# A change to a kernel

A Trainium2 kernel in raw Bass. Each change is traced through the code before it is run; then its result is given, and at the end why.

## The inputs

From the reference program:

~~~python
D_MODEL = 1024
BATCH = 1
SEQ = 256
DEPTH = 2
CHUNK = 64
N_MIXERS = 3
ALPHA = (2.0 * DEPTH) ** 0.25
BETA = (8.0 * DEPTH) ** -0.25
LN_EPS = 1e-5
RMS_EPS = 1e-6
SC_WIDTH = 3
MLA_HEADS = 8
QK_NOPE = 128
QK_ROPE = 64
V_HEAD = 128
Q_LORA = 3 * D_MODEL // 8
KV_LORA = D_MODEL // 4
ROPE_THETA = 10000.0
Q_BLOCK = 128
CONF_WIDTH = 31
D_FF = 4 * D_MODEL
N_A = len(range(0, DEPTH, N_MIXERS))
N_B = len(range(1, DEPTH, N_MIXERS))
N_C = len(range(2, DEPTH, N_MIXERS))
N_A_LAYERS = DEPTH // 2
N_B_LAYERS = DEPTH - N_A_LAYERS
EPS = 1e-6
D_RNN = D_MODEL
RG_HEADS = 4
RG_BLOCK = D_RNN // RG_HEADS
CONV_W = 4
RG_C = 8.0
HEAD_DIM = 128
N_HEADS = D_MODEL // HEAD_DIM
D_ATT = N_HEADS * HEAD_DIM
MOBA_BLOCK = 256
MOBA_TOPK = 3
Q_CHUNK = 16
NEG_INF = -1e30
_drawn_inputs = setup_inputs
def setup_inputs(seed=0):
    out = dict(first_inputs(seed))
    for name, value in second_inputs(seed + 1).items():
        if name != "x":
            out[name + "_2"] = value
    return out
def setup_inputs(seed=0):
    import zlib
    import numpy as np
    out = dict(_drawn_inputs(seed))
    spreads = {}
    factors = {'mla_g_q': 8.0,
     'mla_g_kv': 8.0,
     'mla_w_uk': 2.856,
     'norm_g_2': 8.0,
     'rg_conv_b_2': 7.553,
     'rg_b_a_2': 8.0,
     'rg_b_x_2': 8.0,
     'kv_norm_g_2': 8.0,
     'kv_mod_b_2': 8.0,
     'final_norm_g_2': 2.82}
    for name, (base, spread) in spreads.items():
        noise = np.random.default_rng([zlib.crc32(name.encode()), seed]).standard_normal(out[name].shape)
        drawn = base * np.exp(spread * noise) if base else spread * noise
        out[name] = jnp.asarray(drawn.astype(out[name].dtype))
    for name, factor in factors.items():
        out[name] = (out[name] * factor).astype(out[name].dtype)
    return out
~~~

## The kernel

This version passes the check below. Parts that the changes do not touch are left out, as marked.

~~~python
from contextlib import ExitStack
import concourse.bass as bass
import numpy as np
from concourse import mybir
F32 = mybir.dt.float32
F32R = mybir.dt.float32r
ALU = mybir.AluOpType
ACT = mybir.ActivationFunctionType
AXX = mybir.AxisListType.X
P = 128
SEQ, D, D_FF = 256, 1024, 4096
TB = SEQ // P
KT = D // P
HEADS = 8
NOPE, ROPE = 128, 64
Q_LORA, KV_LORA = 384, 256
QT, CT = Q_LORA // P, KV_LORA // P
# ... lines 18 to 34 left out
GROUPS = {"sc": MXG, "ff0": FFG, "mla": MXG, "ff1": FFG, "rg": MXG, "mo": MXG}
TAIL = {"sc": 3, "ff0": 3, "mla": 3, "ff1": 3, "rg": 3, "mo": 3}
def piece_table():
    t = []
    def add(phase, kind, n, cols=PIECE):
# ... lines 40 to 64 left out
    ff("ff1")
# ... lines 66 to 83 left out
def carries_mod(phase, kind, g):
    if phase == "sc":
        return kind == "B" and g in (1, 2)
    return phase in ("ff0", "ff1") and (kind == "up" and g >= 2 or kind == "down" and g == FFG - 1)
def stream_table():
    t, m = [], 0
    for n, (key, _) in enumerate(PIECES):
        t.append(("w", n))
        if carries_mod(*key):
            t.append(("mod", m))
            m += 1
    return t
STREAM = stream_table()
AT = {item: n for n, item in enumerate(STREAM)}
WIDTH = [COLS[n] if kind == "w" else PIECE for kind, n in STREAM]
GATE_FIRST = (0, MXG - 1)
def unit_table():
# ... lines 101 to 121 left out
    t.extend(("ff1", g) for g in range(FFG))
# ... lines 123 to 133 left out
NORMS = ("init", "ln0", "ln1", "ln2", "rs1", "rs2kv")
TR = {key: n for n, key in enumerate((name, b, q) for name in NORMS for b in range(TB) for q in range(2))}
SCALED = ("rs1", "rs2kv")
PARTS = {name: 4 if name in SCALED else 2 for name in NORMS}
# ... lines 138 to 158 left out
SQUARES = {"rs1": 2 * TB, "rs2": 2 * TB, "rs3": TB + len(LAST)}
ROOTS = {"ln0": TB, "ln1": TB, "latent": 2 * TB, "ln2": TB, "ln3": 2 * TB, "rs2": TB, "rs3": TB}
HIDDEN = {"sc": MXG, "ff0": FFG, "ff1": FFG, "rg": MXG}
SIGNALS = {
    "relu": {"ff0": FFG, "ff1": FFG},
    "hidden_high": HIDDEN,
    "hidden_low": {p: n - FILL * (p in ("ff0", "ff1")) for p, n in HIDDEN.items()},
    "token_hidden": {"ff0": FILL, "ff1": FILL},
    "turned": {"ff0": FILL, "ff1": FILL},
# ... lines 168 to 171 left out
    "z_ready": {"rs1": 2 * TB, "rs2": 2 * TB},
    "xT_high": {p: TB * PARTS[p] for p in NORMS},
    "xT_low": {p: TB * PARTS[p] for p in NORMS},
    "staged_0": {p: 2 * TB for p in SCALED},
# ... lines 176 to 184 left out
def nth(signal, phase, i=0):
    count = 0
    if signal == "rstd_ready":
        phase, i = {"ln3": ("ln3", 2 * i), "rs1": ("ln3", 2 * i + 1)}.get(phase, (phase, i))
    for p, n in SIGNALS[signal].items():
        if p == phase:
            return count + i + 1
        count += n
    raise KeyError((signal, phase))
COL_WIDTHS = {"mod_b": 2 * NMOD, "norm_g0": KT, "norm_g1": KT, "kv_g": KT,
# ... lines 195 to 201 left out
MOD = {name: KT * n for n, name in enumerate(["shift0", "scale0", "gate0", "shift1", "scale1", "gate1",
                                              "kv_shift", "kv_scale"])}
def build(nc, weights, gates_in, x_in, cols_in, consts_in, rows_in, out):
    with ExitStack() as ctx:
        def sb(name, shape, dt=F32):
            return ctx.enter_context(nc.sbuf_tensor(name, shape, dt))
# ... lines 208 to 214 left out
        stage = sb("stage", [P, 2, 512])
        rows = sb("rows", [P, 2, D])
        consts = sb("consts", [P, 2 * P + 2 * SEQ])
        ones = sb("ones", [P, P])
# ... lines 219 to 230 left out
        kT_f, area_f = flat(kT), flat(area)
        c_row, c_half = kT_f[:, 1024:], area_f[:, 1024:]
# ... lines 233 to 243 left out
        def col(name, n=0):
            return cols[:, COL[name] + n:COL[name] + n + 1]
        def colrange(name, n=KT, start=0):
            return cols[:, COL[name] + start:COL[name] + start + n]
        def mcol(name, n):
            return modcol[:, MOD[name] + n:MOD[name] + n + 1]
        def mrange(name):
            return modcol[:, MOD[name]:MOD[name] + KT]
        Y = [[ctx.enter_context(nc.psum_tensor(f"Y{b}{h}", [P, 512], F32)) for h in range(2)] for b in range(TB)]
        bank = [ctx.enter_context(nc.psum_tensor(f"bank{n}", [P, 512], F32)) for n in range(PBANKS)]
        modulation = {"rs1": (lambda kt: A0[:, kt:kt + 1], lambda kt: mcol("shift0", kt)),
                      "rs2kv": (lambda kt: AK[:, kt:kt + 1], lambda kt: mcol("kv_shift", kt)),
                      "rs2": (lambda kt: A1[:, kt:kt + 1], lambda kt: mcol("shift1", kt))}
        def tok(b):
            return slice(b * P, (b + 1) * P)
        def sem(name):
            return ctx.enter_context(nc.semaphore(name))
        raw_in = [sem(f"raw_in{n}") for n in range(RAW)]
        half_high, half_low = sem("half_high"), sem("half_low")
        w_high_ready = sem("w_high_ready")
        raw_done = sem("raw_done")
        product = sem("product")
        transposed = sem("transposed")
        summed = sem("summed")
        evacuated = [sem(f"evacuated{n}") for n in range(PBANKS)]
        latent = sem("latent")
        c_in, c_tanh, mod_ready = sem("c_in"), sem("c_tanh"), sem("mod_ready")
        S = {name: sem(name) for name in SIGNALS}
        relu, hidden_high, hidden_low = S["relu"], S["hidden_high"], S["hidden_low"]
        x_in_done = [sem(f"x_in_done{b}") for b in range(TB)]
        part_in = [sem(f"part_in{n}") for n in range(3)]
        ident_in_done, consts_in_done, cols_in_done = sem("ident_in_done"), sem("consts_in_done"), sem("cols_in_done")
        gain_in, shift_in, key_turn_in = sem("gain_in"), sem("shift_in"), sem("key_turn_in")
        ones_ready, lam_exp_in, lam_exp = sem("ones_ready"), sem("lam_exp_in"), sem("lam_exp")
        prm_ready, columns_ready = sem("prm_ready"), sem("columns_ready")
        kpe_ready, lora_ready, lora_high, lora_low, rope_ready = sem("kpe_ready"), sem("lora_ready"), sem("lora_high"), sem("lora_low"), sem("rope_ready")
        crossed_ready, scored = sem("crossed_ready"), sem("scored")
        u_ready, conv_ready = sem("u_ready"), sem("conv_ready")
        gates_in_done = [sem(f"gates_in_done{n}") for n in range(2)]
        gate_tanh, decay_ready, ratio_ready, root_ready = sem("gate_tanh"), sem("decay_ready"), sem("ratio_ready"), sem("root_ready")
        square_ready, rg_hidden = sem("square_ready"), sem("rg_hidden")
# ... lines 285 to 290 stand in the diff
            return bank[UN[key] % PBANKS]
        def last_bank(c0, c1, unit):
            return unit("last")[:, 0:c1 - c0] if c1 == D else Y[1][c0 // 512][:, 0:c1 - c0]
        def await_product(eng, *key):
            eng.wait_ge(product, UN[key] + 1)
        def u_bank(g):
            return Y[g // 2][g % 2]
        def await_evacuated(eng, *key):
            eng.wait_ge(evacuated[UN[key] % PBANKS], UN[key] // PBANKS + 1)
        def evacuates(*key):
            return evacuated[UN[key] % PBANKS]
        def await_transposed(eng, *key):
            eng.wait_ge(transposed, TR[key] + 1)
        def await_piece_used(eng, n):
            phase, kind, i = PIECES[n][0]
# ... lines 306 to 319 left out
        area_v = area_f.rearrange("p (b n) -> p b n", b=TB)
# ... lines 321 to 325 left out
        def score_tile(phase, h, b):
            if phase == "mla":
                return bank_of(phase, "S", h)[:, 0:P] if b == 0 else Y[1][h % 2][:, 0:SEQ]
# ... lines 329 to 331 left out
        def nth_score(phase, h, b):
            pair = (h - h % GT, h - h % GT + 1)
            return nth("row_max", phase, TB * pair[0] + score_order(phase, pair).index((h, b)))
# ... lines 335 to 340 left out
        def _(sp):
# ... lines 342 to 353 left out
            for s, (kind, n) in enumerate(STREAM):
                if s >= RAW:
                    sp.wait_ge(raw_done, s - RAW + 1)
# ... lines 357 to 366 left out
                which = {("sc", "down", 0): 0, ("ff0", "up", 8): 1, ("ff1", "up", 0): 2, ("ff1", "up", 8): 3}.get(key)
# ... lines 368 to 370 left out
                if key == ("rg", "u", 3):
                    await_transposed(sp, "rs1", TB - 1, 1)
# ... lines 373 to 398 left out
        def _(pe):
# ... lines 400 to 409 left out
            def await_piece(n):
                pe.wait_ge(raw_done, AT["w", n] + 1)
            def await_xT(phase, b, kt):
                tiles_of_part = KT // PARTS[phase]
                if kt % tiles_of_part == 0:
                    pe.wait_ge(S["xT_low"], nth("xT_low", phase, PARTS[phase] * b + kt // tiles_of_part))
            def await_high(phase, b, kt):
                tiles_of_part = KT // PARTS[phase]
                if kt % tiles_of_part == 0:
                    pe.wait_ge(S["xT_high"], nth("xT_high", phase, PARTS[phase] * b + kt // tiles_of_part))
# ... lines 420 to 473 left out
            def up_block(dst, n, b, fresh, part=range(KT)):
                step = KT // PARTS[fresh]
# ... lines 476 to 479 left out
            def pair_block(dst, phase, b, fresh):
# ... lines 481 to 485 left out
                step = KT // PARTS[fresh]
# ... lines 487 to 496 left out
            def turn_pair(phase, b):
                pe.wait_ge(S["token_hidden"], nth("token_hidden", phase, b))
# ... lines 499 to 502 left out
            def turn(phase, g):
                pe.wait_ge(S["token_hidden"], nth("token_hidden", phase, g))
# ... lines 505 to 526 left out
            def down(phase, g, b, th=hT_h, tl=hT_l, inside=lambda: None):
# ... lines 528 to 531 left out
                if th is hT_h:
                    t0 = hslot(phase, g)
                    if phase in ("ff0", "ff1") and g < FILL:
                        await_evacuated(pe, phase, b if g < 2 else g)
                    else:
                        pe.wait_ge(hidden_low, nth("hidden_low", phase, g - FILL * (phase in ("ff0", "ff1"))))
# ... lines 538 to 544 left out
                for t in range(GT):
# ... lines 546 to 549 left out
                    dst = [Y[b][h][:, 0:c1 - c0] for h, (c0, c1) in enumerate(cuts)]
# ... lines 551 to 563 left out
            def transposes(name, src, signal=None, blocks=range(TB), z_name=None):
                for b in blocks:
                    for q in range(2):
                        if signal:
                            pe.wait_ge(S[signal], nth(signal, name, 2 * b + q))
                        if z_name:
                            pe.wait_ge(S["z_ready"], nth("z_ready", z_name, 2 * b + (1 if (z_name, b) == ("rs1", 1) else q)))
                        for i in range(4):
                            kt = 4 * q + i
                            last = nc.tensor.transpose(Y[b][q][:, i * P:(i + 1) * P], src[:, b, kt * P:(kt + 1) * P], ident)
# ... lines 574 to 591 left out
            def gate_row(layer, n):
                dst = open_unit("gate", layer, n)
                pe.wait_ge(columns_ready, 2 * layer + n + 1)
                repeated = area_f if layer == 0 else rows[:, 1, :]
                in_order("gate", layer, n)
                for i in range(4):
                    t = 4 * n + i
                    last = nc.tensor.transpose(dst[:, i * P:(i + 1) * P], repeated[:, t * P:(t + 1) * P], ident)
                last.then_inc(product, 1)
# ... lines 601 to 659 left out
            def keep_busy(dst, rhs, times):
                for _ in range(times):
                    mm(dst[:, 0:rhs.shape[-1]], ones[:, :], rhs, start=True, stop=True)
            idle_bank = bank[PBANKS - 1]
            pe.wait_ge(ones_ready, 1)
            keep_busy(idle_bank, ones[:, :], 10)
# ... lines 666 to 669 left out
            keep_busy(idle_bank, ones[:, :], 5)
# ... lines 671 to 678 left out
            def latent_kv(b):
# ... lines 680 to 683 left out
                token_major(Y[b][1][:, 0:KV_LORA], i, KT, KV_LORA, 0, KV_LORA, b, xT_h, xT_l, True, True).then_inc(latent, 1)
            def latent_q(b, n):
                i, width = PI["mla", "dq", n], Q_LORA + ROPE
                await_piece(i)
                last = token_major(Y[b][0][:, 0:width], i, KT // 2, width, 0, width, b, xT_h[:, 4 * n:4 * n + 4, :],
# ... lines 689 to 743 left out
            def await_q(g):
                await_evacuated(pe, "mla", "qn", g)
                if g == 0:
                    await_evacuated(pe, "mla", "kpe")
            attention("mla", project, await_q)
            tail("mla", xT_h, xT_l, lambda: transposes("ln2", x, "x_ready", [0]))
            feed_forward("ff1", "ln2")
            pe.wait_ge(ones_ready, 1)
            def turn_input(g):
                await_evacuated(pe, "rg", "u", g)
                for t in range(GT):
                    for b in range(TB):
                        last = nc.tensor.transpose(u_bank(g)[:, t * SEQ + b * P:t * SEQ + (b + 1) * P],
                                                   buf_a[:, g, b * SEQ + t * P:b * SEQ + (t + 1) * P], ident)
# ... lines 758 to 763 stand in the diff
                    high_tokens(inputs[g], PI["rg", "u", g], 0, "rs1", range(kt, kt + 2))
# ... lines 765 to 772 stand in the diff
            up_block(inputs[1], PI["rg", "u", 1], 1, "rs1", quarter[0])
            turn_input(0)
            up_block(inputs[1], PI["rg", "u", 1], 1, "rs1", quarter[1]).then_inc(product, 1)
            def input_tile(g, t, part=range(KT)):
                n = PI["rg", "u", g]
                await_piece(n)
                dst = u_bank(g)[:, t * SEQ:(t + 1) * SEQ]
                for kt in part:
                    c = (t * KT + kt) * P
                    high, low = w_high[:, n % RING, c:c + P], w_low[:, n % RING, c:c + P]
                    mm(dst, high, xT_h[:, kt, :], start=kt == 0, stop=False)
                    mm(dst, high, xT_l[:, kt, :], start=False, stop=False)
                    last = mm(dst, low, xT_h[:, kt, :], start=False, stop=kt == KT - 1)
                return last
            def gate_product(kind, g):
# ... lines 788 to 816 left out
            def moba_values(b, n, between=lambda: None):
                dst = open_unit("mo", "v", b, n)
                for i in range(2):
# ... lines 820 to 823 left out
                    for pair in (range(4 * i, 4 * i + 2), range(4 * i + 2, 4 * i + 4)):
                        for kt in pair:
# ... lines 826 to 829 left out
                        for kt in pair:
# ... lines 831 to 838 left out
            for n in range(2):
                gate_row(1, n)
# ... lines 841 to 888 left out
        def _(pool):
# ... lines 890 to 893 left out
                pool.wait_ge(pool_chain, chain[0])
            nc.gpsimd.memset(ones[:, :], 1.0).then_inc(ones_ready, 1)
            link(nc.gpsimd.memset(minus_half, -0.5))
            def roots(*names, blocks=range(TB)):
                for b, name in [(b, name) for b in blocks for name in names]:
                    if name in SQUARES:
                        pool.wait_ge(S["squares"], nth("squares", name, 2 * b + 1))
                        link(nc.gpsimd.tensor_scalar(ve[:, b:b + 1], ssum[:, 2 * b:2 * b + 1], ssum[:, 2 * b + 1:2 * b + 2],
                                                     RMS_EPS * D, ALU.add, ALU.add))
                        nc.gpsimd.tensor_tensor(rstd[:, b:b + 1], ve[:, b:b + 1], minus_half[:, 0:1], ALU.pow)\
                            .then_inc(S["rstd_ready"], 1)
                    else:
                        pool.wait_ge(S["var_ready"], nth("var_ready", name, b))
                        root(slice(b, b + 1), mv[:, b, 1:2], LN_EPS)
            def root(n, src, epsilon):
# ... lines 909 to 914 stand in the diff
                    t = 4 * n + i
                    last = nc.gpsimd.tensor_scalar(dst[:, t * P:(t + 1) * P], ones[:, :], mcol(f"gate{layer}", t), None, ALU.mult)
                last.then_inc(columns_ready, 1)
            pool.wait_ge(ident_in_done, 16)
            roots("ln0")
            roots("ln1")
            for b in range(TB):
                for i in range(2):
                    n = TB * i + b
                    pool.wait_ge(S["var_ready"], nth("var_ready", "latent", 2 * b + i))
                    root(slice(n, n + 1), msq[:, n:n + 1], RMS_EPS)
            roots("ln2")
            def first_low(name, part):
                pool.wait_ge(S["xT_high"], nth("xT_high", name, part))
                pool.wait_ge(S["xT_low"], nth("xT_low", name, part) - 1)
                q, c = part // 2, part % 2 * 2 * P
                nc.gpsimd.tensor_tensor(xT_l[:, 2 * part:2 * part + 2, tok(0)],
# ... lines 932 to 946 stand in the diff
            roots("rs2", blocks=[0])
            for part in (1, 2, 3):
                first_low("rs2kv", part)
            roots("rs2", blocks=[1])
            roots("rs3", blocks=[0])
            pool.wait_ge(S["squares"], nth("squares", "rs3", 3))
            link(nc.gpsimd.tensor_scalar(last_sums[:, 0:1], ssum[:, 2:3], ssum[:, 3:4], RMS_EPS * D, ALU.add, ALU.add))
            pool.wait_ge(S["squares"], nth("squares", "rs3", 4))
            link(nc.gpsimd.tensor_scalar(ve[:, 1:2], last_sums[:, 1:2], last_sums[:, 0:1], 0.0, ALU.add, ALU.add))
            nc.gpsimd.tensor_tensor(rstd[:, 1:2], ve[:, 1:2], minus_half[:, 0:1], ALU.pow).then_inc(S["rstd_ready"], 1)
        @block.scalar
        def _(act):
            done = [0]
            act.dma_start(touch[:, 0, :], weights[0:P * 512].rearrange("(p n) -> p n", p=P)[:, 0:16]).then_inc(touched, 16)
            act.dma_start(touch[:, 1, :], x_in[P:2 * P, 0:16]).then_inc(touched, 16)
# ... lines 962 to 964 left out
            def split_ahead(key, ahead=AHEAD):
                while done[0] < len(PIECES) and done[0] <= PI[key] + ahead:
                    n = done[0]
                    s = AT["w", n]
# ... lines 969 to 990 left out
            def norm_transposed(name, blocks=range(TB)):
                for b in blocks:
                    for q in range(2):
                        await_transposed(act, name, b, q)
                        src = Y[b][q][:, :].rearrange("p (t s) -> p t s", t=4)
# ... lines 996 to 1008 left out
            def stage_two(b, q, pair, gain, shift):
                for i in (2 * pair, 2 * pair + 1):
                    last = nc.scalar.activation(stage[:, q, i * P:(i + 1) * P], Y[b][q][:, i * P:(i + 1) * P],
                                                ACT.Identity, scale=gain(4 * q + i), bias=shift(4 * q + i))
                last.then_inc(S[f"staged_{q}"], 1)
            def staged_high(name, b, q, pair):
                act.wait_ge(S[f"staged_{q}"], nth(f"staged_{q}", name, 2 * b + pair))
                t0 = 4 * q + 2 * pair
                nc.scalar.copy(xT_h[:, t0:t0 + 2, tok(b)], stage[:, q, 2 * pair * P:(2 * pair + 2) * P].rearrange("p (t s) -> p t s", t=2))\
                    .then_inc(S["xT_high"], 1)
            def scaled_transposed(name, b, gain, shift):
                await_transposed(act, name, b, 0)
                earlier = nth("xT_low", name, PARTS[name] * b) - 1
                if earlier > 0:
                    act.wait_ge(S["xT_low"], earlier)
                for pair in range(2):
                    stage_two(b, 0, pair, gain, shift)
                    staged_high(name, b, 0, pair)
                for pair in range(2):
                    staged_high(name, b, 1, pair)
            def scaled_alone(name, b, gain, shift):
                for q in range(2):
                    await_transposed(act, name, b, q)
                    for pair in range(2):
                        stage_two(b, q, pair, gain, shift)
                        staged_high(name, b, q, pair)
            def queries_high(b):
                gain, shift = modulation["rs2"]
                act.wait_ge(S["xT_low"], nth("xT_low", "rs2kv", PARTS["rs2kv"] * TB - 1))
                for i in range(4):
                    last = nc.scalar.activation(stage[:, b, i * P:(i + 1) * P], Y[b][0][:, i * P:(i + 1) * P],
                                                ACT.Identity, scale=gain(i), bias=shift(i))
                last.then_inc(S["staged_0"], 1)
                act.wait_ge(S["staged_0"], len(SCALED) * 2 * TB + b + 1)
                nc.scalar.copy(hT_h[:, 0:4, tok(b)], stage[:, b, :].rearrange("p (t s) -> p t s", t=4)).then_inc(S["queries_high"], 1)
                act.wait_ge(S["queries_staged"], b + 1)
                nc.scalar.copy(hT_h[:, 4:6, tok(b)], buf_a[:, b, 0:2 * P].rearrange("p (t s) -> p t s", t=2)).then_inc(S["queries_high"], 1)
            def feed_forward(phase):
                for g in range(FFG):
# ... lines 1048 to 1050 left out
                    if g >= 2:
                        if g - 2 < FILL:
                            act.wait_ge(S["token_hidden"], nth("token_hidden", phase, g - 2))
# ... lines 1054 to 1063 left out
            def exponentials(phase, heads):
# ... lines 1065 to 1067 left out
                for h, b in order:
                    act.wait_ge(S["row_max"], nth_score(phase, h, b if phase == "mla" else TB - 1))
                    keys, c = (b + 1) * P, TB * (h % 2) + b
                    last = nc.scalar.activation(buf_a[:, h % 2, b * SEQ:b * SEQ + keys], score_tile(phase, h, b),
                                                ACT.Exp, bias=nmx[:, c:c + 1], accum_out=rsum[:, c:c + 1])
                    if (h, b) == [pair for pair in order if pair[0] == h][-1]:
# ... lines 1074 to 1081 left out
            def outputs_high(phase, heads):
                for h in heads:
# ... lines 1084 to 1088 left out
                    src = bank_of(phase, "O", h)[:, 0:SEQ] if phase == "mla" else stage[:, h % 2, 0:SEQ]
                    nc.scalar.copy(th[:, t, :], src).then_inc(S["o_high"], 1)
            def tanh_of_c(n):
                act.wait_ge(c_in, 16 * n)
                nc.scalar.activation(c_half, c_row, ACT.Tanh, scale=0.5).then_inc(c_tanh, 1)
            norm_transposed("init", [0])
            await_transposed(act, "init", 1, 0)
            nc.scalar.copy(xT_h[:, 0:4, tok(1)], Y[1][0][:, :].rearrange("p (t s) -> p t s", t=4)).then_inc(S["xT_high"], 1)
            part_high(0, 0, 0, 512)
            await_transposed(act, "init", 1, 1)
            nc.scalar.copy(xT_h[:, 4:8, tok(1)], Y[1][1][:, :].rearrange("p (t s) -> p t s", t=4)).then_inc(S["xT_high"], 1)
# ... lines 1100 to 1115 left out
            nc.scalar.activation(prm[:, 7, :], prm[:, 6, :], ACT.Exp, scale=-1.0).then_inc(lam_exp, 1)
# ... lines 1117 to 1123 left out
            def latent_high(kind, b):
                await_evacuated(act, "mla", kind, b)
                t0, kts, src = (QT, CT, buf_b[:, 1, b * CT * P:(b + 1) * CT * P]) if kind == "tkv" else (0, QT, stage[:, b, 0:QT * P])
# ... lines 1127 to 1167 left out
                    nc.scalar.mul(q_all[:, GT * g:GT * (g + 1), :], bank_of("mla", "qn", g)[:, :].rearrange("p (t s) -> p t s", t=2),
                                  float(NOPE + ROPE) ** -0.5).then_inc(evacuates("mla", "qn", g), 1)
                    if g == 0:
                        latent_values(1)
                if g:
                    outputs_high("mla", heads)
                split_ahead(("mla", "q", 3), g)
            tanh_of_c(2)
            split_ahead(("mla", "down", MXG - 1), FILL)
            norm_transposed("ln2")
            feed_forward("ff1")
            split_ahead(("ff1", "down", FFG - 1), 4)
            rms_squares("rs1", "ln3", 0)
            rms_scale("rs1", 0)
            act.wait_ge(prm_ready, 1)
# ... lines 1183 to 1189 stand in the diff
                for t in range(GT):
                    kt = GT * i + t
                    last = nc.scalar.activation(area_f[:, n * 512 + t * SEQ:n * 512 + (t + 1) * SEQ],
                                                bank_of("rg", kind, i)[:, t * SEQ:(t + 1) * SEQ], ACT.Tanh,
                                                scale=0.5, bias=half_bias[:, kt:kt + 1])
                last.then_inc(evacuates("rg", kind, i), 1)
            def gate_copied(n):
                await_product(act, "gate", 0, n)
                nc.scalar.copy(rows[:, 0, n * 512:(n + 1) * 512], bank_of("gate", 0, n)[:, :]).then_inc(evacuates("gate", 0, n), 1)
            def input_copied(g):
                await_product(act, "rg", "u", g)
                nc.scalar.copy(buf_a[:, g, :], bank_of("rg", "u", g)[:, :]).then_inc(evacuates("rg", "u", g), 1)
            act.wait_ge(S["x_ready"], nth("x_ready", "ln3", 2 * TB - 1))
            for n in range(2):
# ... lines 1204 to 1208 left out
            def output_gate(i):
# ... lines 1210 to 1212 left out
                nc.scalar.activation(thg, bank_of("rg", "g", i)[:, :], ACT.Tanh, scale=0.5).then_inc(gate_tanh, 1)
            for i in range(MXG):
# ... lines 1215 to 1220 left out
                for t in range(GT):
                    kt = GT * i + t
                    c4, src = C4[:, kt:kt + 1], area_f[:, t * SEQ:(t + 1) * SEQ]
                    nc.scalar.activation(stage[:, 0, t * SEQ:(t + 1) * SEQ], src, ACT.Exp, scale=c4, bias=c4)
                    last = nc.scalar.activation(area_f[:, 1024 + t * SEQ:1024 + (t + 1) * SEQ], src, ACT.Tanh, scale=c4, bias=c4)
                last.then_inc(decay_ready, 1)
                act.wait_ge(decay_ready, i + 1)
                nc.scalar.activation(area_f[:, 1536:2048], stage[:, 0, :], ACT.Square).then_inc(square_ready, 1)
                gate_tanhs(i, 1, "x", HBX)
                act.wait_ge(ratio_ready, i + 1)
                nc.scalar.activation(area_f[:, 1024:1536], stage[:, 1, :], ACT.Sqrt, scale=-0.25).then_inc(root_ready, 1)
# ... lines 1232 to 1243 left out
            scaled_transposed("rs2kv", 0, *modulation["rs2kv"])
# ... lines 1245 to 1250 left out
            scaled_transposed("rs2kv", 1, *modulation["rs2kv"])
# ... lines 1252 to 1268 left out
            for g in range(MXG + 1):
# ... lines 1270 to 1272 left out
                if g < MXG:
# ... lines 1274 to 1286 left out
                    nc.scalar.activation(stage[:, :, SEQ:], bank_of("mo", "g", g)[:, :].rearrange("p (t s) -> p t s", t=2),
                                         ACT.Tanh, scale=0.5).then_inc(gate_tanh, 1)
# ... lines 1289 to 1307 left out
        def _(dve):
            chain = [0]
            done = [0]
            tt, ts, stt = nc.vector.tensor_tensor, nc.vector.tensor_scalar, nc.vector.scalar_tensor_tensor
# ... lines 1312 to 1320 left out
            def split_ahead(key, ahead=AHEAD, mods=0):
                stop = AT["w", min(PI[key] + ahead, len(PIECES) - 1)] + mods
                assert all(kind == "mod" for kind, _ in STREAM[stop - mods + 1:stop + 1])
                while done[0] <= stop:
# ... lines 1325 to 1327 left out
                    if kind == "w":
# ... lines 1329 to 1332 left out
                        tt(w_low[:, n % RING, start:COLS[n]], slot[:, start:COLS[n]], f32(w_high[:, n % RING, start:COLS[n]]),
                           ALU.subtract).then_inc(raw_done, 1)
                    else:
# ... lines 1336 to 1340 left out
                        last.then_inc(raw_done, 1)
# ... lines 1342 to 1362 left out
            def layer_norm_sums(name, phase, b):
                dve.wait_ge(summed, DN[phase, GROUPS[phase] - 1, b] + 1)
                residual = [marked(stt(out=Y[b][h][:, :], in0=x[:, b, h * 512:(h + 1) * 512], scalar=ALPHA,
                                       in1=Y[b][h][:, :], op0=ALU.mult, op1=ALU.add)) for h in range(2)]
                for h in range(2):
                    dve.wait_ge(dve_chain, residual[h])
                    last = nc.vector.bn_stats(stats[:, b, 6 * h:6 * h + 6], Y[b][h][:, :])
# ... lines 1370 to 1372 left out
            def layer_norm_apply(name, b, between=lambda: None):
                n = int(name[2])
                dve.wait_ge(gain_in, 16 * (n + 1))
                centred = [marked(stt(out=Y[b][h][:, :], in0=Y[b][h][:, :], scalar=mv[:, b, 0:1],
# ... lines 1377 to 1380 left out
                for h in range(2):
                    dve.wait_ge(dve_chain, centred[h])
                    stt(out=x[:, b, h * 512:(h + 1) * 512], in0=Y[b][h][:, :], scalar=rstd[:, b:b + 1],
                        in1=rows[:, 1, h * 512:(h + 1) * 512], op0=ALU.mult, op1=ALU.add).then_inc(S["x_ready"], 1)
            def gated_residual(phase, layer, b):
# ... lines 1386 to 1391 left out
                for h in range(2):
                    gated.append(marked(stt(out=Y[b][h][:, :], in0=Y[b][h][:, :], scalar=1.0,
                                            in1=gate[:, h * 512:(h + 1) * 512], op0=ALU.mult, op1=ALU.mult)))
                for h in range(2):
                    cut = slice(h * 512, (h + 1) * 512)
                    dve.wait_ge(dve_chain, gated[h])
                    stt(out=x[:, b, cut], in0=x[:, b, cut], scalar=1.0, in1=Y[b][h][:, :],
                        op0=ALU.mult, op1=ALU.add).then_inc(S["x_ready"], 1)
            def staged_low(name, b, part):
                dve.wait_ge(S["xT_high"], nth("xT_high", name, PARTS[name] * b + part))
                q, c = part // 2, part % 2 * 2 * P
                tt(xT_l[:, 2 * part:2 * part + 2, tok(b)], stage[:, q, c:c + 2 * P].rearrange("p (t s) -> p t s", t=2),
                   f32(xT_h[:, 2 * part:2 * part + 2, tok(b)]), ALU.subtract).then_inc(S["xT_low"], 1)
            def split_transposed(name, b, gain, shift, parts=range(4)):
                await_transposed(dve, name, b, 1)
                for pair in range(2):
                    for i in (2 * pair, 2 * pair + 1):
                        last = ts(stage[:, 1, i * P:(i + 1) * P], Y[b][1][:, i * P:(i + 1) * P], gain(4 + i), shift(4 + i),
                                  ALU.mult, ALU.add)
                    last.then_inc(S["staged_1"], 1)
                    if pair in parts:
                        staged_low(name, b, pair)
                for part in (2, 3):
                    if part in parts:
                        staged_low(name, b, part)
                if parts == range(4):
                    dve.wait_ge(S["xT_low"], nth("xT_low", name, PARTS[name] * b + 3))
            def low_transposed(name, b):
                for q in range(2):
                    dve.wait_ge(S["xT_high"], nth("xT_high", name, 2 * b + q))
# ... lines 1422 to 1427 stand in the diff
                    last = stt(out=dst, in0=mrange(scale), scalar=1.0, in1=colrange(gain), op0=ALU.add, op1=ALU.mult)
                link(last)
                ts(prm[:, 0:3, :], prm[:, 0:3, :], float(D) ** 0.5, None, ALU.mult).then_inc(prm_ready, 1)
                dve.wait_ge(prm_ready, 1)
            def layer_norms(name, phase, before, between, after):
                last_piece = (phase, "down", GROUPS[phase] - 1)
                split_ahead(last_piece, before)
                layer_norm_sums(name, phase, 0)
                layer_norm_apply(name, 0)
                split_ahead(last_piece, between)
                low_transposed(name, 0)
                layer_norm_sums(name, phase, 1)
                layer_norm_apply(name, 1)
                if callable(after):
                    after()
# ... lines 1443 to 1445 left out
            def feed_forward(phase):
                for g in range(FFG):
# ... lines 1448 to 1454 left out
                    squared.then_inc(S["token_hidden"] if g < FILL else evacuates(phase, g), 1)
# ... lines 1456 to 1463 left out
            def softmax(phase, heads):
# ... lines 1465 to 1476 left out
                for h in heads:
# ... lines 1478 to 1480 left out
                    for b in range(TB):
                        p = buf_a[:, h % 2, b * SEQ:b * SEQ + (b + 1) * P]
                        ts(p, p, rinv[:, c + b:c + b + 1], None, ALU.mult).then_inc(S["probs"], 1)
            def outputs_low(phase, heads):
                for h in heads if phase == "mo" else ():
                    await_product(dve, phase, "O", h)
                    stt(out=stage[:, h % 2, 0:SEQ], in0=bank_of(phase, "O", h)[:, 0:SEQ], scalar=0.5, in1=o_gate(h),
                        op0=ALU.mult, op1=ALU.mult).then_inc(evacuates(phase, "O", h), 1)
                for h in heads:
# ... lines 1490 to 1494 left out
                    else:
                        tt(tl[:, t, :], stage[:, h % 2, 0:SEQ], f32(th[:, t, :]), ALU.subtract).then_inc(S["o_low"], 1)
            low_transposed("init", 0)
            for q in range(2):
                dve.wait_ge(S["xT_high"], nth("xT_high", "init", 2 + q))
                tt(xT_l[:, 4 * q:4 * q + 4, tok(1)], Y[1][q][:, :].rearrange("p (t s) -> p t s", t=4),
                   f32(xT_h[:, 4 * q:4 * q + 4, tok(1)]), ALU.subtract).then_inc(S["xT_low"], 1)
# ... lines 1502 to 1506 left out
            def softplus_of_lambda():
                lam, r2, s, d, poly, s2 = colrange("lam"), prm[:, 8, :], prm[:, 9, :], prm[:, 10, :], prm[:, 11, :], prm[:, 5, :]
                ts(HBA, colrange("rg_ba"), 0.5, None, ALU.mult)
                link(ts(HBX, colrange("rg_bx"), 0.5, None, ALU.mult))
                dve.wait_ge(lam_exp, 1)
                e = prm[:, 7, :]
                link(ts(d, e, 2.0, None, ALU.add))
# ... lines 1514 to 1516 left out
                link(ts(poly, s2, 1.0 / 15, None, ALU.mult))
# ... lines 1518 to 1520 left out
                link(ts(r2, r2, -2.0 * RG_C / 4, None, ALU.mult))
# ... lines 1522 to 1525 left out
            link(ts(r2, lam, -1.0, 0.0, ALU.mult, ALU.max))
            link(ts(prm[:, 7, :], lam, 0.0, None, ALU.max))
            tt(prm[:, 6, :], prm[:, 7, :], r2, ALU.add).then_inc(lam_exp_in, 1)
            ch = area_f[:, 0:GT * (SEQ + 2)].rearrange("p (t s) -> p t s", t=GT)
            conv = area_f[:, 1024:1536].rearrange("p (t s) -> p t s", t=GT)
            link(nc.vector.memset(ch[:, :, 0:2], 0.0))
            for g in range(MXG):
# ... lines 1533 to 1540 left out
                for t in range(GT):
                    last = ts(conv[:, t, :], ch[:, t, 2:2 + SEQ], col("sc_w", 2 * KT + GT * g + t), None, ALU.mult)
                link(last)
                for k in (1, 0):
                    for t in range(GT):
                        last = stt(out=conv[:, t, :], in0=ch[:, t, k:k + SEQ], scalar=col("sc_w", k * KT + GT * g + t),
# ... lines 1547 to 1550 left out
                tt(buf_b[:, g % 2, :], bank_of("sc", "B", g)[:, :], area_f[:, 1024:1536], ALU.mult).then_inc(evacuates("sc", "B", g), 1)
# ... lines 1552 to 1556 left out
            def latent_squares(i, b):
                n, src = TB * i + b, Y[b][0][:, 0:Q_LORA] if i else Y[b][1][:, 0:KV_LORA]
# ... lines 1559 to 1563 left out
            def latent_normed(i, b):
                n, src = TB * i + b, Y[b][0][:, 0:Q_LORA] if i else Y[b][1][:, 0:KV_LORA]
                await_rstd("latent", 2 * b + i)
                ts((cqn if i else ckvn)[:, b, :], src, rstd[:, n:n + 1], None, ALU.mult).then_inc(lora_ready, 1)
            def latent_gained(i, b):
                kts, gain, unit = (QT, "g_q", ("mla", "tq", b)) if i else (CT, "g_kv", ("mla", "tkv", b))
                dst = stage[:, b, 0:QT * P] if i else buf_b[:, 1, b * CT * P:(b + 1) * CT * P]
                await_product(dve, *unit)
                for kt in range(kts):
                    last = ts(dst[:, kt * P:(kt + 1) * P], bank_of(*unit)[:, kt * P:(kt + 1) * P], col(gain, kt), None, ALU.mult)
                last.then_inc(evacuates(*unit), 1)
            def latent_low(i, b):
                dve.wait_ge(lora_high, 2 * b + i + 1)
                t0, kts, src = (0, QT, stage[:, b, 0:QT * P]) if i else (QT, CT, buf_b[:, 1, b * CT * P:(b + 1) * CT * P])
                tt(hT_l[:, t0:t0 + kts, tok(b)], src.rearrange("p (t s) -> p t s", t=kts), f32(hT_h[:, t0:t0 + kts, tok(b)]),
                   ALU.subtract).then_inc(lora_low, 1)
            def rope_key(b):
                k, half = Y[b][0][:, Q_LORA:Q_LORA + ROPE], ROPE // 2
# ... lines 1582 to 1592 left out
            def rope(g):
# ... lines 1594 to 1596 left out
                scale = float(NOPE + ROPE) ** -0.5
                stt(out=area[:, 5, :], in0=src[:, 0:SEQ], scalar=scale, in1=cosT, op0=ALU.mult, op1=ALU.mult).then_inc(evacuates(*key), 1)
                link(stt(out=area[:, 6, :], in0=area[:, 7, :], scalar=scale, in1=sinT, op0=ALU.mult, op1=ALU.mult))
# ... lines 1600 to 1626 left out
                        dve.wait_ge(rope_ready, g)
                    rope(g)
                split_ahead(("mla", "q", 2), g)
                if g:
                    outputs_low("mla", heads)
            layer_norms("ln2", "mla", 2, FILL, FILL)
            silu_of_c(2)
            feed_forward("ff1")
            split_ahead(("ff1", "down", FFG - 1), 3)
            layer_norm_sums("ln3", "ff1", 0)
            layer_norm_apply("ln3", 0)
            modulation_parameters()
            layer_norm_sums("ln3", "ff1", 1)
            layer_norm_apply("ln3", 1)
# ... lines 1641 to 1646 stand in the diff
            def convolved(g):
                uc, u = kT[:, 2 * (g % 2):2 * (g % 2) + 2, :], u_bank(g)
                dve.wait_ge(u_ready, g + 1)
                for t in range(GT):
                    kt = GT * g + t
                    last = ts(uc[:, t, :], u[:, t * SEQ:(t + 1) * SEQ], col("rg_w", 3 * KT + kt), col("rg_cb", kt), ALU.mult, ALU.add)
                link(last)
                for k in (2, 1, 0):
                    late = 3 - k
                    for t in range(GT):
                        last = stt(out=uc[:, t, late:], in0=u[:, t * SEQ:(t + 1) * SEQ - late],
                                   scalar=col("rg_w", k * KT + GT * g + t), in1=uc[:, t, late:], op0=ALU.mult, op1=ALU.add)
                    if k:
                        link(last)
# ... lines 1661 to 1667 left out
            for i in range(MXG):
                uc = kT_f[:, (i % 2) * 512:(i % 2 + 1) * 512]
                sg = kT_f[:, 1024 + (i % 2) * 512:1024 + (i % 2 + 1) * 512]
                th_x, th_l, ratio = area_f[:, 512:1024], area_f[:, 1024:1536], stage[:, 1, :]
# ... lines 1672 to 1679 left out
                stt(out=ratio, in0=area_f[:, 1536:2048], scalar=1.0, in1=th_l, op0=ALU.add, op1=ALU.mult).then_inc(ratio_ready, 1)
# ... lines 1681 to 1686 left out
                for t in range(GT):
                    last = nc.vector.tensor_tensor_scan(hs[:, t * SEQ:(t + 1) * SEQ], stage[:, 0, t * SEQ:(t + 1) * SEQ],
# ... lines 1689 to 1703 left out
            split_transposed("rs2kv", 0, *modulation["rs2kv"], [0])
            gated_residual("rg", 0, 1)
            split_ahead(("rg", "down", MXG - 1), 4)
            dve.wait_ge(S["xT_low"], nth("xT_low", "rs2kv", 3))
            split_transposed("rs2kv", 1, *modulation["rs2kv"])
            def queries_staged(b):
                gain, shift = modulation["rs2"]
                for i in range(4):
                    last = ts(buf_a[:, b, i * P:(i + 1) * P], Y[b][1][:, i * P:(i + 1) * P], gain(4 + i), shift(4 + i), ALU.mult, ALU.add)
                last.then_inc(S["queries_staged"], 1)
            def queries_low(b):
                for q, (t0, t1, src) in enumerate(((0, 4, stage[:, b, :]), (4, 6, buf_a[:, b, 0:2 * P]))):
# ... lines 1716 to 1730 left out
            for g in range(MXG + 1):
# ... lines 1732 to 1734 left out
                if g < MXG:
# ... lines 1736 to 1739 left out
                    stt(out=q_all[:, t0:t0 + GT, :], in0=stage[:, :, SEQ:], scalar=1.0,
# ... lines 1741 to 1770 left out
            ts(x[:, 1, 0:512], z[:, 1, 0:512], rstd[:, 1:2], None, ALU.mult).then_inc(last_scaled[0], 1)
# ... lines 1772 to 1777 left out
def piece_of(i, phase, kind, g):
    sl = slice(g * GT * P, (g + 1) * GT * P)
    if kind == "down":
        w = {"sc": i["sc_w_out"][0], "ff0": i["ff_w2"][0], "mla": i["mla_w_o"][0], "ff1": i["ff_w2"][1],
# ... lines 1782 to 1807 left out
def pack_weights(i):
    mod = np.concatenate([i["mod_w_2"][0], i["mod_w_2"][1], i["kv_mod_w_2"]], axis=1)
    parts = []
    for kind, n in STREAM:
        if kind == "mod":
            a = mod[:, n * 2 * P:(n + 1) * 2 * P].T.reshape(2, P, D).transpose(1, 0, 2).reshape(P, -1)
# ... lines 1814 to 1821 left out
def pack_cols(i):
    def c(v):
        return v.reshape(-1, P).T
    of = {"mod_b": np.concatenate([c(i["mod_b_2"][0]), c(i["mod_b_2"][1]), c(i["kv_mod_b_2"])], axis=1),
# ... lines 1826 to 1855 left out
~~~

## The check

Each version is built for the chip and then run in the instruction-level simulator with its race detector on. The run must end, and the outputs must be finite and agree with the reference within bounds. A version can fail by a data race, a semaphore race, a deadlock, NaN or inf, wrong values, a read of memory that it has not written, or a refusal by the build. The simulator fills memory that was never written with NaN and refuses most reads of bytes that still belong to an earlier tile.

## Change 1, to the kernel above

~~~diff
--- before.py
+++ after.py
@@ -285,6 +285,7 @@
         gated_ready, scan_ready = sem("gated_ready"), sem("scan_ready")
         dve_chain, pool_chain = sem("dve_chain"), sem("pool_chain")
         touched, gained = sem("touched"), sem("gained")
+        second_staged = sem("second_staged")
         last_scaled = [sem(f"last_scaled{h}") for h in range(2)]
         last_half, final_gain, out_ready, out_done = sem("last_half"), sem("final_gain"), sem("out_ready"), sem("out_done")
         def bank_of(*key):
@@ -758,6 +759,7 @@
                 last.then_inc(u_ready, 1)
             inputs = [open_unit("rg", "u", g) for g in range(2)]
             transposes("rs1", z, blocks=[0], z_name="rs1")
+            gate_row(0, 0)
             quarter = [range(0, KT // 2), range(KT // 2, KT)]
             for kt in range(0, KT, 2):
                 for g in range(2):
@@ -765,8 +767,7 @@
                 for g in range(2):
                     low_tokens(inputs[g], PI["rg", "u", g], 0, "rs1", range(kt, kt + 2))
             transposes("rs1", z, blocks=[1], z_name="rs1")
-            for n in range(2):
-                gate_row(0, n)
+            gate_row(0, 1)
             in_order("rg", "u", 0)
             up_block(inputs[0], PI["rg", "u", 0], 1, "rs1").then_inc(product, 1)
             in_order("rg", "u", 1)
@@ -909,6 +910,13 @@
                 link(nc.gpsimd.tensor_scalar(ve[:, n], src, 1.0, epsilon, ALU.mult, ALU.add))
                 nc.gpsimd.tensor_tensor(rstd[:, n], ve[:, n], minus_half[:, 0:n.stop - n.start], ALU.pow)\
                     .then_inc(S["rstd_ready"], 1)
+            def raw_columns():
+                pool.wait_ge(S["token_hidden"], nth("token_hidden", "ff1", 0))
+                pool.wait_ge(raw_done, AT["mod", MOD["gate0"] // 2 + KT // 2 - 1] + 1)
+                for t in range(KT):
+                    last = nc.gpsimd.tensor_scalar(area_f[:, t * P:(t + 1) * P], ones[:, :], mcol("gate0", t),
+                                                   col("mod_b", MOD["gate0"] + t), ALU.mult, ALU.add)
+                last.then_inc(columns_ready, 2)
             def repeated_columns(layer, n):
                 dst = area_f if layer == 0 else rows[:, 1, :]
                 for i in range(4):
@@ -932,15 +940,14 @@
                                         stage[:, q, c:c + 2 * P].rearrange("p (t s) -> p t s", t=2),
                                         xT_h[:, 2 * part:2 * part + 2, tok(0)].bitcast(F32), ALU.subtract)\
                     .then_inc(S["xT_low"], 1)
+            raw_columns()
             roots("ln3", "rs1", blocks=[0])
-            pool.wait_ge(mod_ready, 1)
-            repeated_columns(0, 0)
             first_low("rs1", 0)
             roots("ln3", blocks=[1])
             for part in (1, 2, 3):
                 first_low("rs1", part)
             roots("rs1", blocks=[1])
-            repeated_columns(0, 1)
+            pool.wait_ge(mod_ready, 1)
             pool.wait_ge(rg_hidden, MXG)
             for n in range(2):
                 repeated_columns(1, n)
@@ -1183,7 +1190,17 @@
             scaled_alone("rs1", 0, *modulation["rs1"])
             rms_squares("rs1", "ln3", 1)
             rms_scale("rs1", 1, [0])
-            scaled_transposed("rs1", 1, *modulation["rs1"])
+            gain, shift = modulation["rs1"]
+            await_transposed(act, "rs1", 1, 0)
+            act.wait_ge(S["xT_low"], nth("xT_low", "rs1", PARTS["rs1"]) - 1)
+            nc.scalar.activation(stage[:, 0, 0:P], Y[1][0][:, 0:P], ACT.Identity, scale=gain(0), bias=shift(0))\
+                .then_inc(S["staged_0"], 1)
+            act.wait_ge(second_staged, 1)
+            staged_high("rs1", 1, 0, 0)
+            stage_two(1, 0, 1, gain, shift)
+            staged_high("rs1", 1, 0, 1)
+            for pair in range(2):
+                staged_high("rs1", 1, 1, pair)
             thg = rows[:, 1, 0:512]
             def gate_tanhs(i, n, kind, half_bias):
                 await_product(act, "rg", kind, i)
@@ -1422,6 +1439,7 @@
                     tt(xT_l[:, 4 * q:4 * q + 4, tok(b)], Y[b][q][:, :].rearrange("p (t s) -> p t s", t=4),
                        f32(xT_h[:, 4 * q:4 * q + 4, tok(b)]), ALU.subtract).then_inc(S["xT_low"], 1)
             def modulation_parameters():
+                dve.wait_ge(columns_ready, 2)
                 tt(modcol[:, :], modcol[:, :], colrange("mod_b", 2 * NMOD), ALU.add).then_inc(mod_ready, 1)
                 dve.wait_ge(mod_ready, 1)
                 for dst, scale, gain in ((A0, "scale0", "norm_g0"), (A1, "scale1", "norm_g1"), (AK, "kv_scale", "kv_g")):
@@ -1641,6 +1659,9 @@
             await_rstd("rs1", 1)
             ts(z[:, 1, 512:], x[:, 1, 512:], rstd[:, 1:2], None, ALU.mult).then_inc(S["z_ready"], 1)
             dve.wait_ge(S["xT_low"], nth("xT_low", "rs1", 3))
+            gain, shift = modulation["rs1"]
+            await_transposed(dve, "rs1", 1, 0)
+            ts(stage[:, 0, P:2 * P], Y[1][0][:, P:2 * P], gain(1), shift(1), ALU.mult, ALU.add).then_inc(second_staged, 1)
             split_transposed("rs1", 1, *modulation["rs1"])
             split_ahead(("ff1", "down", FFG - 1), 4)
             hs = rows[:, 1, 512:1024]
~~~

### Trace

1. The hunks in order.
- Hunk 1 adds semaphore `second_staged`.
- Hunk 2 (PE) issues `gate_row(0, 0)` right after the rs1 block 0 transposes: reads `area_f[:, 0:512]`, writes a `bank`, waits on `columns_ready`, increments `product`.
- Hunk 3 (PE) leaves only `gate_row(0, 1)` after the block 1 transposes.
- Hunk 4 (Pool) adds `raw_columns`: writes `area_f[:, 0:1024]` from `ones`, raw `modcol` and `cols`; waits on `token_hidden` and `raw_done`; increments `columns_ready` by 2.
- Hunk 5 (Pool) calls it before `roots("ln3", "rs1", blocks=[0])`, drops both `repeated_columns(0, n)`, and moves the `mod_ready` wait later.
- Hunk 6 (ACT) unrolls `scaled_transposed("rs1", 1)`; ACT stages columns 0:128 of `stage[:, 0]` from `Y[1][0]` and waits on `second_staged`.
- Hunk 7 (DVE) waits `columns_ready >= 2` before adding `mod_b` into `modcol`.
- Hunk 8 (DVE) stages columns 128:256 of `stage[:, 0]` from `Y[1][0]` and increments `second_staged`.

2. `columns_ready` counts. `gate_row` waits for `2 * layer + n + 1`: 1, 2, 3, 4. The single `then_inc(columns_ready, 2)` jumps 0 to 2 and meets the first two; `repeated_columns(1, n)` gives 3 and 4. Can different increments meet one wait? All come from Pool, each value has one source, so no.

3. Values in `raw_columns`. The op computes `ones * mcol("gate0", t) + col("mod_b", MOD["gate0"] + t)`. `MOD["gate0"]` is 16, so columns 16 to 23 of both `modcol` and `mod_b` are used, the same pairing as the later whole add. Operands are SBUF only, both pointer scalars fp32, legal on GpSimd. The result equals the old one provided `modcol` is still raw.

4. Is `modcol` raw and written at that read? A mod piece covers `2 * P` columns of `mod`, so two `modcol` columns; columns 16 to 23 are pieces 8 to 11, and `16 // 2 + 8 // 2 - 1 = 11`. The wait is `raw_done >= AT["mod", 11] + 1`. From `carries_mod` with FFG = 4096/256 = 16: sc carries 2 pieces, ff0 carries 15 (2 to 16), ff1 carries 15, total 32, matching 64 columns. Piece 11 passes during ff0. The writes of the mod branch are left out; the printed `last.then_inc(raw_done, 1)` ends it. The later overwrite is held by `dve.wait_ge(columns_ready, 2)`, which closes the write-after-read.

5. The earlier write to `area_f[:, 0:1024]`. It now lands after `token_hidden` for ff1 group 0, an increment DVE attaches to `squared` after MLA and `silu_of_c(2)`. The printed earlier users are `ch` (sc, 0:516), and `c_half` and `conv` from 1024 up. Whether MLA or ff1 use the first 1024 columns is in lines left out. The printed lines show no clash.

6. A cycle through hunk 7? `raw_columns` needs ff1 group 0 and piece 11, both before `modulation_parameters` on DVE. It precedes `roots("ln3", ...)`, which DVE's `layer_norm_apply("ln3", 0)` depends on, and it needs nothing later from DVE. No cycle forms.

7. The removed `mod_ready` wait on Pool. What followed it, the dropped `repeated_columns(0, n)` apart: `first_low("rs1", ...)` and `roots`, none of which reads `modcol`. `repeated_columns(1, n)` reads `gate1` and still has the wait ahead of it.

8. `gate_row(0, 0)` moved up. The old order of `product` increments was gate 0, gate 1, u 0, u 1; the printed block 0 token loops show no increment, so the order `UN` expects is kept. `open_unit` and `in_order` are left out. Its bank wait concerns an earlier unit, and `inputs` were already opened before it in the old code. Nothing printed breaks here.

9. `staged_0` counts. rs1 has 4 increments. Block 0 gives 1 and 2. For block 1 the single activation gives 3, which `staged_high("rs1", 1, 0, 0)` awaits as `nth = 2*1 + 0 + 1 = 3`; `stage_two(1, 0, 1)` gives 4. That copy reads `stage[:, 0, 0:256]`: columns 0:128 are covered by value 3 and 128:256 by `second_staged >= 1`. The read-after-write is closed on both halves.

10. DVE's new write to `stage[:, 0, 128:256]`. Earlier readers are ACT's `staged_high` for block 0 and Pool's `first_low("rs1", 0)`. DVE first waits `xT_low >= nth("xT_low", "rs1", 3)`, the last `first_low`, which is chained by its `- 1` waits and sits behind `xT_high`. ACT waits on the same value, `nth(..., 4) - 1`. `gain(1)` and `shift(1)` were finished by DVE's own `prm_ready` wait.

11. The PSUM reads of `Y[1][0]`. The tensor is `[P, 512]` fp32, 2048 bytes per partition, one whole bank over all four quadrants. ACT issues `nc.scalar.activation(stage[:, 0, 0:P], Y[1][0][:, 0:P], ...)` after two waits: `transposed >= TR["rs1", 1, 0] + 1` and the `xT_low` value of step 10. DVE issues `ts(stage[:, 0, P:2 * P], Y[1][0][:, P:2 * P], ...)` after exactly those two waits. Does anything order the two reads? ACT's `wait_ge(second_staged, 1)` comes after its activation, so it orders only the copy and `stage_two(1, 0, 1)`. DVE's waits on ACT through `xT_high` in `staged_low` come after the `ts`. The last shared link before is `z_ready`, which feeds the transposes both wait for. Both engines are released by the same increments and read one bank together.

12. Do disjoint columns or read-only access save it? The Trainium skill, PSUM — Partial Sum Buffer, states that any two engines on one bank and quadrant collide, a ScalarE read with a VectorE read included, on the same bytes or on disjoint columns, and that guarding must go by bank. The old code gave ACT `Y[1][0]` and DVE `Y[1][1]` in this stretch, one bank each. The new pair is an unordered bank conflict.

13. The rest of the stretch. `stage_two(1, 0, 1)` reads `Y[1][0][:, 256:512]` after `second_staged`, so that pair is ordered. `split_transposed` keeps to `Y[1][1]`, and its `staged_1` and `xT_low` counts are unchanged. PE's later write to `u_bank(2) = Y[1][0]` follows `xT_low` increments that depend on ACT's copy behind `second_staged`.

14. Weighing. Steps 2 to 10 and 13 close on printed lines, with step 5 and step 8 resting partly on lines left out. Step 11 leaves a ScalarE read and a VectorE read of bank `Y[1][0]` with no semaphore between them on any schedule. The forecast is a PSUM bank conflict reported as a data race at the rs1 block 1 staging; a pass would need the detector to let two reads of one bank go by.

Verdict before the run: it fails with a data race (chance of passing: 20 in 100).

### Result

The version failed with a data race.

~~~text
PsumBankConflict: PSUM bank conflict (core 0): Activation READ(Y10) and the earlier DVE READ(Y10) both use PSUM bank 2, partitions 0-31, and nothing orders them: the earlier instruction is DVE instruction #496 and engine Activation is only synchronized with DVE instructions through #495.
Prior Instruction I-8081 : DVE TensorScalarPtr wait:S[transposed]>=19 out=[dt.float32@stage_set+128:[[1024, 128], [1, 128]]] in=[dt.float32@Y10_set+128:[[512, 128], [1, 128]], dt.float32@prm_set+1:[[96, 128], [1, 1]], dt.float32@modcol_set+1:[[64, 128], [1, 1]]] op0=AluOpType.mult reverse0=False op1=AluOpType.add reverse1=False apply_transpose=False is_tensor_scalar_addr=False is_scalar_tensor_tensor=False is_tensor_tensor_scan=False negate_second_output=False  update:S[second_staged]++1
Current Instruction I-6746 : ACT Activation wait:S[xT_low]>=20 out=[dt.float32@stage_set:[[1024, 128], [1, 128]]] in=[dt.float32@Y10_set:[[512, 128], [1, 128]], dt.float32@modcol_set:[[64, 128], [1, 1]], dt.float32@prm_set:[[96, 128], [1, 1]], 0] func=ActivationFunctionType.Identity  update:S[staged_0]++1
~~~

## Trying a fix

Step 11 found it. The message's earlier instruction, DVE #496, is the `ts` that reads `Y[1][0][:, P:2 * P]` and updates `second_staged`. Activation's read of `Y[1][0][:, 0:P]` is synchronized with DVE only through #495. The repair tried here is to order these two reads of bank 2.

~~~diff
--- before.py
+++ after.py
@@ -1662,4 +1662,5 @@
             gain, shift = modulation["rs1"]
             await_transposed(dve, "rs1", 1, 0)
+            dve.wait_ge(S["staged_0"], nth("staged_0", "rs1", 2))
             ts(stage[:, 0, P:2 * P], Y[1][0][:, P:2 * P], gain(1), shift(1), ALU.mult, ALU.add).then_inc(second_staged, 1)
             split_transposed("rs1", 1, *modulation["rs1"])
~~~

DVE now waits for `staged_0` to reach 3, which ACT's first block 1 activation supplies, before it reads `Y[1][0]`. ACT's next read follows `second_staged`, so all three reads are ordered. The activation needs nothing from the new DVE `ts`, so no cycle forms, and count 4 comes after the wait. The remaining risk is a fault that the first one hid, likely in the early `gate_row(0, 0)` or in `area_f`, where left-out lines matter. Chance of passing: 85 in 100.

The patched version passed the check.

The pass confirms that no report remains once DVE's read waits for ACT's first one, and shows no fault behind it in the simulator; the patched version was not run on a chip. The patch cures the fault. It gives up the overlap of the two staging reads and keeps the column split. Moving `act.wait_ge(second_staged, 1)` above ACT's activation would order the pair the other way; that was not run. The forecast's hidden-fault risk rested on left-out lines.

## Why change 1 failed

The rule comes from the Trainium skill, PSUM — Partial Sum Buffer: two engines on one bank and quadrant collide, read against read and on disjoint columns too. By that page, where the two reads overlap in time on a chip, the readers mostly get wrong data and the run ends with status 1004. The failing version was not run on a chip. Before the change, DVE's `split_transposed` read only `Y[1][1]` in this stretch, while ACT read `Y[1][0]`.

The trace in hindsight. The forecast was right. Step 11 decided it, and step 12 supplied the rule. Step 5's list of printed earlier users is incomplete: `rope` also writes `area[:, 5, :]` and `area[:, 6, :]` and reads `area[:, 7, :]`. The shape of `area` is left out; with rows of `SEQ` columns these start at column 1280, so the step's conclusion about the first 1024 columns stands.

Several steps rested on left-out lines: step 4 on `FFG` = 16 and the mod branch's writes, step 5 on the users of `area_f[:, 0:1024]`, step 8 on `open_unit` and `in_order`, step 13 on PE's waits before writing `u_bank(2)`. Step 14 names only steps 5 and 8, so its claim that steps 4 and 13 close on printed lines is too strong. The patched version keeps every hunk of the change, and its pass bears out the conclusions of steps 2 to 10 and 13 for the simulator only. The hunks were run together, so none is proven alone. The trace named no second fault, and the run showed none.

To carry over. When a change splits the evacuation of one PSUM tile between ScalarE and VectorE by columns, check whether both parts lie in one bank and quadrant. If they do, semaphore waits, direct or through another engine, must order the two reads themselves, not only the consumer of their outputs. The same holds for any two accesses of one bank and quadrant, one by each of these engines, reads and writes alike.
